# A change to a kernel

A Trainium2 kernel in raw Bass. Each change is traced through the code before it is run; then its result is given, and at the end why.

## The inputs

From the reference program:

~~~python
D_MODEL = 1024
BATCH = 1
SEQ = 512
DEPTH = 2
N_EVEN = (DEPTH + 1) // 2
N_ODD = DEPTH // 2
POOL_WINDOWS = (2, 4, 8, 16)
POOL_GROUPS = 4
POOL_WIDTH = D_MODEL // 2
POOL_GDIM = POOL_WIDTH // POOL_GROUPS
SGU_GROUPS = 4
SGU_WIDTH = D_MODEL // 2
SGU_GDIM = SGU_WIDTH // SGU_GROUPS
SGU_CHUNK = 128
EVEN_IN = POOL_WIDTH + 2 * SGU_WIDTH
EVEN_MIX = POOL_WIDTH + SGU_WIDTH
NSA_HEADS = 8
NSA_KV_GROUPS = 2
NSA_HPG = NSA_HEADS // NSA_KV_GROUPS
NSA_HEAD_DIM = 64
NSA_WIDTH = NSA_HEADS * NSA_HEAD_DIM
NSA_KV_WIDTH = NSA_KV_GROUPS * NSA_HEAD_DIM
CMP_BLOCK = 32
CMP_STRIDE = 16
CMP_HIDDEN = 128
SEL_BLOCK = 64
SEL_TOPK = 16
WINDOW = 512
Q_BLOCK = 128
FORCE_SCORE = 1.0e4
ROPE_THETA = 500000.0
ROPE_DIM = NSA_HEAD_DIM // 4
RET_HEADS = 4
RET_HEAD_DIM = 128
RET_WIDTH = RET_HEADS * RET_HEAD_DIM
RET_CHUNK = 128
RET_THETA = 10000.0
ODD_IN = NSA_WIDTH + 6 * NSA_KV_WIDTH + 3 * NSA_HEADS + 4 * RET_WIDTH
ODD_MIX = NSA_WIDTH + RET_WIDTH
NEG_INF = -1.0e30
SEG = 128
def setup_inputs(seed=0):
    out = dict(first_inputs(seed))
    for name, value in second_inputs(seed + 1).items():
        if name != "x":
            out[name + "_2"] = value
    return out
def setup_inputs(seed=0):
    import zlib
    import numpy as np
    out = dict(_drawn_inputs(seed))
    spreads = {}
    factors = {'ev_sgu_ln_b': 4.5,
     'od_cmp_k_pos': 8.0,
     'attn_norm_2': 3.878,
     'out_norm_dil_2': 5.611,
     'out_norm_fox_2': 5.974,
     'ffn_norm_2': 7.216,
     'b_router_group_2': 8.0,
     'b_router_expert_2': 8.0,
     'final_norm_2': 2.728}
    for name, (base, spread) in spreads.items():
        noise = np.random.default_rng([zlib.crc32(name.encode()), seed]).standard_normal(out[name].shape)
        drawn = base * np.exp(spread * noise) if base else spread * noise
        out[name] = __import__('jax').numpy.asarray(drawn.astype(out[name].dtype))
    for name, factor in factors.items():
        out[name] = (out[name] * factor).astype(out[name].dtype)
    return out
~~~

## The kernel

This version passes the check below. Parts that the changes do not touch are left out, as marked.

~~~python
import numpy as np
from contextlib import ExitStack
import concourse.bass as bass
from concourse import mybir
fp32 = mybir.dt.float32
fp32r = mybir.dt.float32r
bf16 = mybir.dt.bfloat16
i32 = mybir.dt.int32
ALU = mybir.AluOpType
ACT = mybir.ActivationFunctionType
AX = mybir.AxisListType
P = 128
# ... lines 13 to 37 left out
QA_, KA_, VA_, QF_, KF_, VF_, FP_ = 0, 512, 1024, 1536, 2048, 2560, 3072
TW = 640
class Chain:
    def __init__(self, eng, sem, base=0):
        self.eng, self.sem, self.n = eng, sem, base
# ... lines 43 to 47 left out
def program(nc, a, out):
# ... lines 49 to 52 left out
    with ctx:
# ... lines 54 to 72 left out
        ST = nc.alloc_sbuf_tensor_at("ST", [P, 2112], fp32, offset=ST_AT)
# ... lines 74 to 82 left out
        ident = sb("ident", [P, P])
# ... lines 84 to 91 left out
        PB = ctx.enter_context(nc.psum_tensor("PB", [P, 8, 512], fp32))
# ... lines 93 to 112 left out
        def split_chunk(eng, name, n, it=0):
            c, o = chunks[n], (n % 3) * WR
            raw, high = slice(o, o + c["words"]), slice(o + HW, o + HW + c["words"])
            if name == "act":
                eng.wait_ge(ring_full[n % 3], it * 32 + c["value"])
                nc.scalar.activation(RING_R[:, high], RING[:, raw], ACT.Copy).then_inc(s_whi, 1)
# ... lines 119 to 142 left out
        class Sig:
            def __init__(self, name, total):
                if name not in shared:
                    shared[name] = [sem(name), 0]
                self.sem, self.base = shared[name]
                shared[name][1] += total
            def at(self, v):
                return self.sem, v + self.base
        class Norm:
# ... lines 152 to 165 left out
            def squares(self, act, m):
# ... lines 167 to 170 left out
                for i, (c0, c1) in enumerate(self.parts):
# ... lines 172 to 177 left out
            def scale(self, act, m):
                if self.deferred:
                    return
                for i, (c0, c1) in enumerate(self.parts):
                    act.wait_ge(*self.rec.at(m * len(self.parts) + i + 1))
                    nc.scalar.activation(Y[:, m, c0:c1], self.src[:, m, c0:c1], ACT.Copy,
                                         scale=stat[:, 32 + 8 * i + m:33 + 8 * i + m]).then_inc(self.xn.sem, 1)
            def high(self, act, m):
                for u in (2 * m, 2 * m + 1):
                    act.wait_ge(*self.raw.at(u + 1))
                    nc.scalar.activation(self.place(HTH, u), RAW[:, u % 2, :].rearrange("p (a b) -> p a b", a=4),
                                         ACT.Copy).then_inc(self.hi.sem, 1)
# ... lines 190 to 223 left out
            def turn(self, pe, m):
                if self.deferred and self.src_by_tile:
                    pe.wait_ge(self.ready[0][m], 16)
                elif self.normed and not self.deferred:
# ... lines 228 to 230 left out
                for hf in range(2):
# ... lines 232 to 234 left out
                    for k in range(4):
                        t = nc.tensor.transpose(PB[:, u % 4, k * P:(k + 1) * P],
                                                (self.src if self.deferred else Y)[:, m, (4 * hf + k) * P:(4 * hf + k + 1) * P], ident[:])
# ... lines 238 to 240 left out
        class Proj:
            def __init__(self, name, norm, w, width, dst, fn, paired=None, order=None, banks=8):
                self.name, self.norm, self.dst, self.fn, self.paired, self.banks = name, norm, dst, fn, paired, banks
                self.cols = [(c, min(c + 512, width)) for c in range(0, width, 512)]
# ... lines 245 to 249 left out
                for j, (c0, c1) in enumerate(self.cols):
# ... lines 251 to 268 left out
            def pe(self, pe, between=None):
                for j, (c0, c1) in enumerate(self.cols):
# ... lines 271 to 292 left out
            def wait_cols(self, eng, n):
                for e in ("act", "dve"):
                    eng.wait_ge(*self.out[e].at(sum(w[0] == e for w in self.who[:MT * n])))
            def taken(self, eng, name, j, m, dst, src, func):
# ... lines 297 to 301 left out
                elif self.norm.deferred:
# ... lines 303 to 306 left out
            def take(self, eng, name, after=None, before=None):
                for j, (c0, c1) in enumerate(self.cols):
# ... lines 309 to 311 left out
                    for m in range(MT):
                        u = MT * j + m
                        e, func = self.fn(u)
                        if e != name:
                            continue
# ... lines 317 to 324 left out
            def take_steps(self, eng, name, steps):
                last = len(self.cols) - 1
                for j, (c0, c1) in enumerate(self.cols):
# ... lines 328 to 349 left out
        class Down:
# ... lines 351 to 423 left out
            def split_hidden(self, eng, name, j):
                f, o = self.ffn, 2 * (j % 4)
                z = Z[:, 2 * j * 512:(2 * j + 2) * 512].rearrange("p (a t) -> p a t", a=2)
                if name == "act":
                    eng.wait_ge(*f.hid.at(3 + 2 * j + 2))
                    eng.wait_ge(*(f.rows01.at(1) if j == 0 else f.um.at(FT) if j < 4 else self.free.at(j - 3)))
                    nc.scalar.activation(HTH[:, o:o + 2, :], z, ACT.Copy).then_inc(self.xhi.sem, 1)
# ... lines 431 to 693 left out
        def ev_gates(pe):
            pe.wait_ge(s_ev, 16 * 8)
            for g in range(4):
                t = nc.tensor.transpose(PB[:, 0, g * P:(g + 1) * P], sguW[:, g, :], ident[:])
# ... lines 698 to 729 left out
            def at(*calls):
                def go(pe):
                    for f, g in calls:
                        f(pe, g)
                return go
# ... lines 735 to 737 left out
        def ev_last_pe(pe):
            p_ev.wait_all(pe)
            for g in range(4):
                for i in range(MT):
                    t = nc.tensor.transpose(PB[:, 4 + g, i * P:(i + 1) * P], Ze[:, i, 512 + g * P:512 + (g + 1) * P], ident[:])
                t.then_inc(e_um.sem, 1)
        def even_act(act):
# ... lines 745 to 747 left out
            def diff(g):
# ... lines 749 to 751 left out
                nc.scalar.activation(diffT[:, g % 2, :], PB[:, 1 + g % 2, :], ACT.Copy).then_inc(e_ds.sem, 1)
            def pooled(g):
                act.wait_ge(*e_pm.at(g + 1))
                nc.scalar.activation(mixed[:, g, :], PB[:, 3, :], ACT.Copy, scale=pscale[:, g:g + 1]).then_inc(e_ya.sem, 1)
            def at(*calls):
                return lambda: [f(g) for f, g in calls]
# ... lines 758 to 762 left out
            for k in range(4):
                act.wait_ge(*e_ya.at(k + 1))
                nc.scalar.activation(HTH[:, k, :], mixed[:, k, :], ACT.Copy).then_inc(e_hi, 1)
            split_to(act, "act", d_ev.n0 + 2)
            for k in range(4, KT):
                act.wait_ge(*e_yb.at(k - 3))
                nc.scalar.activation(HTH[:, k, :], mixed[:, k, :], ACT.Copy).then_inc(e_hi, 1)
# ... lines 770 to 828 left out
        alt = lambda u: ("dve", None) if u % 2 == 0 else ("act", ACT.Copy)
# ... lines 830 to 932 left out
        def ret_pool_scaled(pool):
            for i, (rope, base) in enumerate(((RET_Q, RQ_), (RET_K, RK_))):
# ... lines 935 to 948 left out
        def ret_turn(pe, h):
# ... lines 950 to 955 left out
            for i, base in enumerate((RQ_, RK_)):
                for m in range(MT):
                    t = nc.tensor.transpose(PB[:, i, m * P:(m + 1) * P], Zo[:, m, base + h * RD:base + (h + 1) * RD], ident[:])
# ... lines 959 to 989 left out
        def ret_qT(h):
            nc.scalar.wait_ge(*t_mm.at(2 * h + 1))
            nc.scalar.activation(rqk_T[h % 2][0], PB[:, 0, :], ACT.Copy).then_inc(t_ev.sem, 1)
# ... lines 993 to 995 left out
        def ret_states(h):
            nc.scalar.wait_ge(*t_s.at(2 * h + 2))
            nc.scalar.activation(Rstate, PB[:, 3, 0:(MT - 1) * RD].rearrange("p (m d) -> p m d", d=RD), ACT.Copy).then_inc(r_st.sem, 1)
# ... lines 999 to 1002 left out
        def ret_taken(h):
            nc.scalar.wait_ge(*t_o.at(h + 1))
            nc.scalar.activation(ret_rows(h), PB[:, 2, :].rearrange("p (m d) -> p m d", m=MT), ACT.Copy).then_inc(r_oe.sem, 1)
# ... lines 1006 to 1048 left out
        PRn = [dead[s][:, 0:1024].rearrange("p (a n) -> p a n", a=2) for s in range(2)]
        PTn = [dead[2 + s][:, 0:1024].rearrange("p (a n) -> p a n", a=2) for s in range(2)]
        def turn_queries(pe, c):
# ... lines 1052 to 1059 left out
            for m in range(MT):
                t = nc.tensor.transpose(PB[:, c, m * P:(m + 1) * P], Zo[:, m, c * P:(c + 1) * P], ident[:])
            t.then_inc(a_qm, 1)
        def queries_act(c):
            nc.scalar.wait_ge(a_qm, c + 1)
            nc.scalar.activation(qTn[:, c, :], PB[:, c, :], ACT.Copy, scale=0.125).then_inc(a_qe, 1)
# ... lines 1066 to 1069 left out
        def turn_keys(pe):
            roped(pe, ROPE_KS)
            pe.wait_ge(c_b, 4)
            for r, base in enumerate((KS_, KW_)):
                for m in range(MT):
                    t = nc.tensor.transpose(PB[:, r, m * P:(m + 1) * P], Zo[:, m, base:base + P], ident[:])
# ... lines 1076 to 1080 left out
        def cmp_turn(pe, i):
# ... lines 1082 to 1087 left out
            for g in range(2):
                for m in range(MT):
                    rows = Zo[:, m, base + g * DH:base + (g + 1) * DH]
                    n = P if m < MT - 1 else P - 1
                    nc.tensor.transpose(PB[0:DH, g, m * P + 1:m * P + 1 + n], rows[0:n, :], ident[0:n, 0:n])
                    t = nc.tensor.matmul(PB[DH:P, g, m * P:(m + 1) * P], rows, ident[:], start=True, stop=True)
# ... lines 1094 to 1140 left out
            def at(*calls):
                def go(pe):
                    for f, x in calls:
                        f(pe, x)
                return go
# ... lines 1146 to 1201 left out
            def head2():
                ret_masked(2)
                ret_kT(3)
                ret_normed(0)
                ret_stats(1)
            def head3():
                rope_dve(dve, ch, 6, (ROPE_Q,), rtmp)
                ret_masked(3)
                ret_normed(1)
                ret_stats(2)
            def head3_out():
                queries_dve(1)
                ret_normed(2)
                ret_stats(3)
            p_od.take_steps(dve, "dve", {(1, 0): lambda: angles_dve(dve, ch), (2, 0): rope_kw_rq, (3, 0): rope_rk,
                                         (4, 0): rope_kc_ks, (4, 1, 1): lambda: cmp_blocks(1), (5, 0): lambda: (keys_dve(), first_head()),
                                         (5, 1, 1): head1, (5, 1, 3): head2, (6, 0): head3, (6, 1, 1): head3_out,
                                         (6, 1, 3): lambda: queries_dve(3)})
            ret_normed(3)
        NSA = [(c, i, r) for c in range(4) for i in range(MT) for r in range(2)]
        NU = len(NSA)
        Y_SEQ = [0, 4, 5, 1, 6, 7, 2, 3]
        RET_AT = {11: 4, 13: 5, 19: 6, 21: 7}
        OUT_AT = {9: 0, 17: 1, 25: 2}
        CMP_AT = {5: 0, 7: 1}
        SPLIT_AT = {14: 1, 22: 2}
        Pc = WK[:, 1024:2048].rearrange("p (a n) -> p a n", a=2)
        PTc = WK[:, 2048:3072].rearrange("p (a n) -> p a n", a=2)
        y_mm = sem("ret_yT_mm")
        y_hi = Sig("attn_y_high", KT)
        y_lo = Sig("attn_y_low", KT)
        a_cs = sem("cmp_attn_mm")
        a_ce = sem("cmp_exp")
        a_cr = sem("cmp_softmax_steps")
        a_cp = sem("cmp_PT")
        a_s = Sig("attn_scores", NU)
        a_mx = Sig("attn_max", 2 * NU)
        SLIDE = T + (MT - 1) * P
# ... lines 1240 to 1253 stand in the diff
                w = width(u)
                if u >= 2:
                    pe.wait_ge(*a_ex.at(2 * u - 2))
                for a in range(2):
                    h = slice(a * DH, (a + 1) * DH)
                    t = nc.tensor.matmul(PB[:, 2 * (u % 2) + a, 0:w], qTn[h, c, i * P:(i + 1) * P], kTn[h, r, 0:w],
                                         start=True, stop=True)
                t.then_inc(a_s.sem, 1)
# ... lines 1262 to 1269 stand in the diff
                q = slice(c * NQ, (c + 1) * NQ)
                for a in range(2):
                    t = nc.tensor.matmul(PB[a * DH:(a + 1) * DH, 6 + c % 2, :], vcc[q, a, :], PTc[q, a, :],
                                         start=(c > 0), stop=(c == 0))
                return t
            def values(u):
                c, i, r = NSA[u]
                if u % 8 == 0 and c:
# ... lines 1278 to 1285 stand in the diff
                        v0 = (VS_, VW_)[r] + a * DH
                        t = nc.tensor.matmul(PB[a * DH:(a + 1) * DH, 6 + c % 2, i * P:(i + 1) * P], Zo[:, b, v0:v0 + DH],
                                             PTn[u % 2][:, a, b * P:(b + 1) * P], start=False,
                                             stop=(c > 0 and u % 8 == 7 and b == nb - 1))
                if u % 8 == 7:
                    if c == 0:
                        t = cmp_values(0)
                    t.then_inc(a_o.sem, 1)
            def turn_cmp(a):
                pe.wait_ge(a_cr, 6 + a)
                for i in range(MT):
                    t = nc.tensor.transpose(PB[:, 7, i * P:(i + 1) * P], Pc[:, a, i * P:(i + 1) * P], ident[:])
                t.then_inc(a_cs, 1)
            def turn_ret(k, bank):
                pe.wait_ge(t_y, MT)
                pe.wait_ge(*y_lo.at(Y_SEQ.index(k)))
                for m in range(MT):
                    t = nc.tensor.transpose(PB[:, bank, m * P:(m + 1) * P], Y[:, m, k * P:(k + 1) * P], ident[:])
                t.then_inc(y_mm, 1)
            pe.wait_ge(a_qe, 2)
            pe.wait_ge(a_qd, 2)
            scores(0)
            scores(1)
            p_od.wait_all(pe)
            for a in range(2):
                nc.tensor.matmul(PB[:, 4 + a, :], ident_b[:], cmask_b[:].unsqueeze(2).to_broadcast([P, MT, 4, NQ]),
                                 start=True, stop=False)
            for i in range(MT):
                for c in range(4):
                    for a in range(2):
                        h = slice(a * DH, (a + 1) * DH)
                        t = nc.tensor.matmul(PB[:, 4 + a, (4 * i + c) * NQ:(4 * i + c + 1) * NQ], qTn[h, c, i * P:(i + 1) * P],
                                             kcT[h, :], start=False, stop=(i == MT - 1 and c == 3))
            t.then_inc(a_cs, 1)
            nc.tensor.matmul(PB[:, 6, :], zero_b[:], causal_b[:].unsqueeze(1).to_broadcast([P, MT, P]), start=True, stop=False)
            pe.wait_ge(a_cr, 2)
# ... lines 1322 to 1328 stand in the diff
                        pe.wait_ge(a_cp, 1)
                    turn_cmp(CMP_AT[u])
# ... lines 1331 to 1336 stand in the diff
        def y_low(dve, k, bank):
            dve.wait_ge(*y_hi.at(Y_SEQ.index(k) + 1))
            nc.vector.tensor_tensor(HTL[:, k, :], PB[:, bank, :], HTH[:, k, :].bitcast(fp32), ALU.subtract).then_inc(y_lo.sem, 1)
        def nsa_act(act):
            def exps(u):
                act.wait_ge(*a_mx.at(2 * u + 2))
                if u >= 2:
                    act.wait_ge(*a_t.at(2 * u - 2))
                for a in range(2):
                    nc.scalar.activation(PRn[u % 2][:, a, 0:width(u)], PB[:, 2 * (u % 2) + a, 0:width(u)], ACT.Exp,
                                         bias=nmax[:, u % 2, a:a + 1], scale=-1.0,
                                         accum_out=nden[:, u // 2 % 4, u % 2, a:a + 1]).then_inc(a_ex.sem, 1)
            exps(0)
            for u in range(NU):
                if u + 1 < NU:
                    exps(u + 1)
                if u == 1:
                    act.wait_ge(a_cr, 2)
                    nc.scalar.activation(WK[:, 1024:2048], WK[:, 1024:2048], ACT.Exp).then_inc(a_ce, 1)
                if u in CMP_AT:
                    act.wait_ge(a_cs, CMP_AT[u] + 2)
                    nc.scalar.activation(PTc[:, CMP_AT[u], :], PB[:, 7, :], ACT.Copy).then_inc(a_cp, 1)
                if u in OUT_AT:
                    act.wait_ge(*a_o.at(OUT_AT[u] + 1))
                    y_high(act, OUT_AT[u], 6 + OUT_AT[u] % 2)
                if u in RET_AT:
                    act.wait_ge(y_mm, RET_AT[u] - 3)
# ... lines 1364 to 1372 stand in the diff
            def maxima(u):
                dve.wait_ge(*a_s.at(u + 1))
                w, x = width(u), (MT - 1 - NSA[u][1]) * P
                for a in range(2):
                    s = PB[:, 2 * (u % 2) + a, 0:w]
                    nc.vector.tensor_tensor_reduce(s, s, slide[:, x:x + w], -1.0, 3.0e38, ALU.add, ALU.min, nmax[:, u % 2, a:a + 1]
                                                   ).then_inc(a_mx.sem, 1)
            def normed(u):
                dve.wait_ge(*a_ex.at(2 * u + 2))
                nc.vector.reciprocal(nosc[:, u % 4, 0:2], nden[:, u // 2 % 4, u % 2, :]).then_inc(a_r.sem, 1)
                dve.wait_ge(*a_r.at(u + 1))
                if width(u) > 2 * P:
                    rows_scaled(nc.vector, u, 0).then_inc(a_n0.sem, 1)
            dve.wait_ge(s_ret, 32)
            maxima(0)
            maxima(1)
            dve.wait_ge(a_cs, 1)
            cs = PB[:, 4:6, :].rearrange("p a (j n) -> p a j n", n=NQ)
            nc.vector.tensor_reduce(cmax[:], cs, AX.X, ALU.max, negate=True).then_inc(a_cr, 1)
            dve.wait_ge(a_cr, 1)
            dve.wait_ge(*t_gn.at(RH))
            nc.vector.tensor_tensor(Pc.rearrange("p a (j n) -> p a j n", n=NQ), cs,
                                    cmax[:].unsqueeze(3).to_broadcast([P, 2, 16, NQ]), ALU.add).then_inc(a_cr, 1)
            for u in range(NU):
                normed(u)
                if u + 2 < NU:
                    maxima(u + 2)
                if u == 2:
                    dve.wait_ge(a_ce, 1)
                    nc.vector.tensor_reduce(cden[:], Pc.rearrange("p a (j n) -> p a j n", n=NQ), AX.X, ALU.add).then_inc(a_cr, 1)
                    dve.wait_ge(a_cr, 3)
                    nc.vector.reciprocal(cden[:], cden[:]).then_inc(a_cr, 1)
                    dve.wait_ge(a_cr, 4)
                    dve.wait_ge(o_gate, 2)
                    nc.vector.tensor_tensor(cden[:], cden[:], cgate[:].rearrange("p a i c -> p a (i c)"), ALU.mult).then_inc(a_cr, 1)
                if u - 1 in OUT_AT:
                    y_low(dve, OUT_AT[u - 1], 6 + OUT_AT[u - 1] % 2)
                if u - 1 in RET_AT:
# ... lines 1411 to 1419 stand in the diff
            if a == 0 and width(u) > 2 * P:
                return a_n0.at(wide)
            return a_n1.at(2 * (u + 1) - wide - (1 if a == 0 else 0))
        def rows_scaled(eng, u, a):
            c, i, r = NSA[u]
            p = PRn[u % 2][:, a, 0:width(u)]
            g = 12 * a + 3 * c + 1 + r
            return eng.tensor_scalar(p, p, nosc[:, u % 4, a:a + 1], gate_s[:, i, g:g + 1], ALU.mult, ALU.mult)
        def nsa_pool(pool):
            for u in range(NU):
                pool.wait_ge(*a_r.at(u + 1))
                if width(u) <= 2 * P:
                    rows_scaled(nc.gpsimd, u, 0).then_inc(a_n1.sem, 1)
                rows_scaled(nc.gpsimd, u, 1).then_inc(a_n1.sem, 1)
                if u in (2, 4):
                    a = u // 2 - 1
                    pool.wait_ge(a_cr, 5)
                    p = Pc[:, a, :].rearrange("p (j n) -> p j n", n=NQ)
                    nc.gpsimd.tensor_tensor(p, p, cden[:, a, :].unsqueeze(2).to_broadcast([P, 16, NQ]), ALU.mult).then_inc(a_cr, 1)
                if 5 <= u < 5 + MT:
                    ret_gate_pool(pool, u - 5)
        def y_ready(eng, k):
            eng.wait_ge(*y_lo.at(Y_SEQ.index(k) + 1))
        d_od = Down("od_out", KT, a["od_w_out"][0], 2, y_ready, order=Y_SEQ, ready_m=lambda eng, m: eng.wait_ge(*y_lo.at(KT)))
        n4 = Norm("n4", X, d_od.ready(), [(0, D)], gain=3)
        f1 = GateUp("ffn1", n4, a["ffn_w_gate"][1], a["ffn_w_up"][1])
        d_f1 = Down("ffn1_down", FT, a["ffn_w_down"][1], 3, ffn=f1)
        n5 = Norm("n5", X, d_f1.ready(), [(0, D)], gain=4, deferred=True)
        Z2 = Z[:, 0:MT * W2].rearrange("p (m n) -> p m n", m=MT)
        Z2 = Z[:, 0:MT * W2].rearrange("p (m n) -> p m n", m=MT)
        turned_in = lambda base: [Z2[:, m, base:base + 512] for m in range(MT)]
        qk_T = [WK[:, 0:2048].rearrange("p (c t) -> p c t", c=4), turned_in(KA_), turned_in(QA_), turned_in(KF_)]
        kdT, qdT, kfT, qfT = [[t[:, c, :] for c in range(4)] if i == 0 else t for i, t in enumerate(qk_T)]
        T_SETS = [(KA_, kdT, 1.0), (QA_, qdT, 0.125), (KF_, kfT, 1.0), (QF_, qfT, 0.125)]
        PR2 = ST[:, 0:2048].rearrange("p (s a n) -> p s a n", s=2, a=2)
        PT2 = turned_in(QF_)
        PT2 = [[PT2[2 * s + a].rearrange("p (k n) -> p k n", k=4) for a in range(2)] for s in range(2)]
        JUNK = WK[:, 2048:3072]
        rb = sb("rb", [NH * 4, NH])
# ... lines 1459 to 1480 left out
        def forget_split_act():
            nc.scalar.wait_ge(s_2, 16 * 3)
            nc.scalar.wait_ge(b_dr, 16)
            nc.scalar.activation(fp_h, fp_raw, ACT.Copy).then_inc(g_w, 1)
# ... lines 1485 to 1497 left out
        def rstd_diagonals(pool):
            for m in range(MT):
                pool.wait_ge(*n5.rec.at(m + 1))
                nc.gpsimd.tensor_scalar(Y[:, 0, m * P:(m + 1) * P], ident[:], stat[:, 32 + m:33 + m], ones[:, 0:1],
# ... lines 1502 to 1505 left out
        def turn_pe(s):
            def go(pe):
# ... lines 1508 to 1513 left out
                for c in range(4):
                    for m in range(MT):
                        t = nc.tensor.transpose(PB[:, c, m * P:(m + 1) * P], Z2[:, m, base + c * P:base + (c + 1) * P], ident[:])
                    t.then_inc(q_mm2, 1)
            return go
        def turn_take(s):
            def go(eng):
                base, dst, scale = T_SETS[s]
                act = eng is nc.scalar
                for c in ((0, 2) if act else (1, 3)):
                    eng.wait_ge(q_mm2, 4 * s + c + 1)
                    if act:
                        nc.scalar.activation(dst[c], PB[:, c, :], ACT.Copy, scale=scale).then_inc(q_te["act"], 1)
# ... lines 1527 to 1540 left out
            ch.add(nc.vector.scalar_tensor_tensor(ltT, lfT, -1.0, lfT, ALU.mult, ALU.min))
            ch.add(nc.vector.tensor_scalar(lfT, lfT, 0.0, None, ALU.min))
            dve.wait_ge(g_ex, 2)
            ch.wait()
            ch.add(nc.vector.tensor_tensor(lfT, leT, lfT, ALU.subtract))
            dve.wait_ge(g_z, 1)
            ch.wait()
            ch.add(nc.vector.tensor_tensor_scan(ltT, lfT, lzT, 0.0, ALU.add, ALU.add))
        g_z = sem("forget_zeros")
        def forget_act():
            act = nc.scalar
            act.wait_ge(g_ch, 4)
            nc.scalar.activation(leT, ltT, ACT.Exp).then_inc(g_ex, 1)
            act.wait_ge(g_ex, 1)
            nc.scalar.activation(leT, leT, ACT.Ln, bias=1.0).then_inc(g_ex, 1)
        ohot = ST[0:NH * 4, 0:TW]
        brow = ST[0:NH, TW:2 * TW]
        badd = ST[0:NH, 2 * TW:3 * TW]
        def bias_pe(pe):
            pe.wait_ge(s_2, 16 * 3)
            pe.wait_ge(s_2b, 16 * 2)
            for k, (c0, c1) in enumerate(((0, 512), (512, TW))):
                t = nc.tensor.matmul(PB[0:NH, 2 + k, 0:c1 - c0], rb[:], ohot[:, c0:c1], start=True, stop=True)
            t.then_inc(b_mm, 1)
        s_2b = sem("bias_consts")
        def bias_dve(dve):
            dve.wait_ge(b_mm, 1)
            for k, (c0, c1) in enumerate(((0, 512), (512, TW))):
                nc.vector.tensor_tensor(brow[:, c0:c1], PB[0:NH, 2 + k, 0:c1 - c0], badd[:, c0:c1], ALU.add).then_inc(b_sb, 1)
        bias_raw = [GP[:].rearrange("p s n -> p (s n)").rearrange("p (h t) -> p h t", h=4), Y[:, :, 512:1024]]
        def load_bias(pool, half):
            src = bass.AP(bias_dram.tensor, half * 4 * TW, [[1, P], [TW, 4], [1, T]])
            pool.dma_start(bias_raw[half], src).then_inc(b_ld, 16)
        TWO = [(f, c, i) for f in range(2) for c in range(4) for i in range(MT)]
        NU2 = len(TWO)
        Y2_AT = {24: 0, 26: 1, 27: 2, 29: 3}
        tmin = sb("two_min", [P, 2, 2])
        tden = sb("two_den", [P, 4, 2])
        t_qk = Sig("attn_scores", NU2)
# ... lines 1580 to 1587 stand in the diff
        t_n1 = Sig("attn_rows_head1", NU2 + NU2 // 2)
        t_sq = Sig("norm_square", 2 * MT)
        t_st = Sig("norm_stats", 2)
        t_rs = Sig("norm_rstd", 2)
        t_acc = sem("two_squares_added")
        t_ss = sem("two_squares_mm")
        t_sc = sem("two_squares_taken")
        t_half = sem("two_dil_out_mm")
        t_hx = sem("two_dil_out_added")
        t_yh = Sig("attn_y_high", KT)
        t_yl = Sig("attn_y_low", KT)
        ACC = [JUNK[:, 0:512], WK[:, 0:512]]
        SQ = JUNK[:, 512:1024]
        SUMS_AT = 22
        def width2(u):
            return (TWO[u][2] + 1) * P
        def normed2_at(u, a):
            wide = sum(width2(v) > 2 * P for v in range(u + 1))
            if a == 0 and width2(u) > 2 * P:
                return t_n0.at(wide)
            return t_n1.at(2 * (u + 1) - wide - (1 if a == 0 else 0))
        def rows2_scaled(eng, u, a):
            p = PR2[:, u % 2, a, 0:width2(u)]
            return eng.tensor_scalar(p, p, tden[:, u % 4, a:a + 1], ones[:, 0:1], ALU.mult, ALU.mult)
        def sums_pe(pe, f, o):
            pe.wait_ge(t_acc, 3 * (f + 1))
            for m in range(MT):
                t = nc.tensor.matmul(o[:, m:m + 1], ACC[f][:, m * P:(m + 1) * P], ones[:, 0:1], start=True, stop=True)
            t.then_inc(t_ss, 1)
        def sums_dve(dve, f, o):
# ... lines 1618 to 1623 stand in the diff
                w = width2(u)
                q, k = ((qdT, kdT), (qfT, kfT))[f]
                if u >= 2:
                    pe.wait_ge(*t_ex.at(2 * u - 2))
                if u == SUMS_AT + 2:
                    sums_pe(pe, 0, DIL_SUMS)
                for a in range(2):
                    h = slice(a * DH, (a + 1) * DH)
                    t = nc.tensor.matmul(PB[:, 2 * (u % 2) + a, 0:w], q[c][h, i * P:(i + 1) * P], k[c][h, 0:w],
                                         start=True, stop=(f == 0))
                if f == 1:
                    for a in range(2):
                        t = nc.tensor.matmul(PB[:, 2 * (u % 2) + a, i * P:w], ident_b[:], causal_b[:], start=False, stop=True)
                t.then_inc(t_qk.sem, 1)
# ... lines 1638 to 1645 stand in the diff
                n = 4 * f + c
# ... lines 1647 to 1654 stand in the diff
                    for a in range(2):
                        t = nc.tensor.matmul(PB[a * DH:(a + 1) * DH, 6 + n % 2, i * P:(i + 1) * P],
                                             Z2[:, b, v0 + a * DH:v0 + (a + 1) * DH], PT2[u % 2][a][:, b, :],
                                             start=(b == 0), stop=(b == nb - 1))
                if i == MT - 1:
                    t.then_inc(t_out.sem, 1)
            p_2.wait_all(pe)
            turned_wait(pe, 4)
            scores(0)
            scores(1)
# ... lines 1665 to 1673 stand in the diff
            nc.scalar.activation(HTH[:, k, :], PB[:, 6 + k % 2, :], ACT.Copy, scale=gains[:, 5, k:k + 1]).then_inc(t_yh.sem, 1)
        def y2_low(dve, k):
            dve.wait_ge(*t_yh.at(k + 1))
            dve.wait_ge(*t_sq.at(k + 1))
            nc.vector.scalar_tensor_tensor(HTL[:, k, :], PB[:, 6 + k % 2, :], gains[:, 5, k:k + 1], HTH[:, k, :].bitcast(fp32),
                                           ALU.mult, ALU.subtract).then_inc(t_yl.sem, 1)
        def square2(act, k):
            f, c = k // 4, k % 4
            if k:
                act.wait_ge(t_acc, 3 * f + max(c - 1, 0))
            nc.scalar.activation(SQ if c else ACC[f], PB[:, 6 + k % 2, :], ACT.Square).then_inc(t_sq.sem, 1)
        def root2(act, half):
            act.wait_ge(t_sc, half + 1)
            nc.scalar.activation(stat[:, 24 + 4 * half:28 + 4 * half], stat[:, 8 + 4 * half:12 + 4 * half], ACT.Sqrt,
                                 bias=stat[:, 60:61], scale=1.0 / 512).then_inc(t_st.sem, 1)
        def rstd2(dve, half):
            dve.wait_ge(*t_st.at(half + 1))
            nc.vector.reciprocal(stat[:, 40 + 4 * half:44 + 4 * half], stat[:, 24 + 4 * half:28 + 4 * half]).then_inc(t_rs.sem, 1)
        def two_act(act):
            def exps(u):
                act.wait_ge(*t_mx.at(2 * u + 2))
                if u >= 2:
                    act.wait_ge(*t_tr.at(2 * u - 2))
                w = width2(u)
                for a in range(2):
                    nc.scalar.activation(PR2[:, u % 2, a, 0:w], PB[:, 2 * (u % 2) + a, 0:w], ACT.Exp,
                                         bias=tmin[:, u % 2, a:a + 1], scale=-1.0,
                                         accum_out=tden[:, u % 4, a:a + 1]).then_inc(t_ex.sem, 1)
            exps(0)
            for u in range(NU2):
                if u + 1 < NU2:
                    exps(u + 1)
                if u >= 5 and u % 4 == 1:
                    y2_high(act, u // 4 - 1)
# ... lines 1708 to 1716 stand in the diff
            root2(act, 0)
            root2(act, 1)
        def two_dve(dve):
            def maxima(u):
                f, c, i = TWO[u]
                w = width2(u)
                dve.wait_ge(*t_qk.at(u + 1))
                if u == SUMS_AT + 2:
                    sums_dve(dve, 0, DIL_SUMS)
                for a in range(2):
                    h = 2 * c + a
                    table = CK[h][:, 0:w] if f else bias_raw[h // 4][:, h % 4, w - 1::-1]
                    s = PB[:, 2 * (u % 2) + a, 0:w]
                    nc.vector.tensor_tensor_reduce(s, s, table, -1.0, 3.0e38, ALU.add, ALU.min, tmin[:, u % 2, a:a + 1]
                                                   ).then_inc(t_mx.sem, 1)
            def normed(u):
                dve.wait_ge(*t_ex.at(2 * u + 2))
                nc.vector.reciprocal(tden[:, u % 4, :], tden[:, u % 4, :]).then_inc(t_iv.sem, 1)
                if width2(u) > 2 * P:
                    dve.wait_ge(*t_iv.at(u + 1))
                    rows2_scaled(nc.vector, u, 0).then_inc(t_n0.sem, 1)
            dve.wait_ge(b_ld, 32)
            maxima(0)
            maxima(1)
            for u in range(NU2):
                normed(u)
                if u + 2 in (16, 24):
                    dve.wait_ge(g_ck, 16 * (u // 8))
                if u + 2 < NU2:
                    maxima(u + 2)
                if u >= 6 and u % 4 == 2:
# ... lines 1748 to 1756 stand in the diff
            rstd2(dve, 1)
        def two_pool(pool):
            def added(k):
                f, c = k // 4, k % 4
                if c:
                    pool.wait_ge(*t_sq.at(k + 1))
                    if c >= 2:
                        pool.wait_ge(t_acc, 3 * f + c - 1)
                    nc.gpsimd.tensor_tensor(ACC[f], ACC[f], SQ, ALU.add).then_inc(t_acc, 1)
            for u in range(NU2):
                pool.wait_ge(*t_iv.at(u + 1))
                if width2(u) <= 2 * P:
                    rows2_scaled(nc.gpsimd, u, 0).then_inc(t_n1.sem, 1)
                rows2_scaled(nc.gpsimd, u, 1).then_inc(t_n1.sem, 1)
                if u >= 6 and u % 4 == 2:
                    added(u // 4 - 1)
            added(KT - 1)
        def load_sums(sp, half):
            if half == 0:
                sp.wait_ge(g_dr, 16)
            else:
                sp.wait_ge(g_ck, 16)
                sp.wait_ge(*t_mx.at(NU2))
            src = bass.AP(c_dram.tensor, half * 4 * T, [[0, P], [T, 4], [1, T]])
            sp.dma_start(Y[:, :, half * 512:(half + 1) * 512], src).then_inc(g_ck, 16)
        d_2 = Down("out2", KT, a["w_out_2"][0], None, lambda eng, k: eng.wait_ge(*t_yl.at(k + 1)))
        chunks[d_2.n0 + 1]["done"] = t_half, MT
        n6 = Norm("n6", X, d_2.ready(), [(0, D)], rows=GP[:, 0, :], split=False)
        def out2_pe(pe):
            def tile(j, m, start, stop):
                wh, wl = [x.rearrange("p (k n) -> p k n", n=D) for x in parts(d_2.n0 + j)]
                for kk in range(2):
                    k, c = 2 * j + kk, slice(m * P, (m + 1) * P)
                    for hf in range(2):
                        w = slice(hf * 512, (hf + 1) * 512)
                        t = product(PB[:, 2 * m + hf, :], (HTH[:, k, c], HTL[:, k, c]), (wh[:, kk, w], wl[:, kk, w]),
                                    start=(start and kk == 0), stop=(stop and kk == 1))
                return t
# ... lines 1795 to 2040 left out
        step_of = {p: s for s, p in enumerate(pair_of)}
# ... lines 2042 to 2140 left out
        def moe_pe(pe):
            def turn_rows(s):
# ... lines 2143 to 2145 left out
                for hf in range(2):
                    for k in range(4):
                        t = nc.tensor.transpose(PB[:, hf, k * P:(k + 1) * P],
                                                Xg[:, s % 2, (4 * hf + k) * P:(4 * hf + k + 1) * P], ident[:])
# ... lines 2150 to 2160 left out
            def turn_hidden(s):
                pe.wait_ge(m_h, s + 1)
                for j in range(2):
                    t = nc.tensor.transpose(PB[:, 4 + s % 2, j * P:(j + 1) * P], Hh[:, s % 2, j * P:(j + 1) * P], ident[:])
                t.then_inc(m_ht, 1)
            def down(s):
# ... lines 2167 to 2169 left out
                else:
                    pe.wait_ge(m_wd[s % 2], 32 * sum(x % 3 != 2 for x in range(s % 2, s + 1, 2)))
# ... lines 2172 to 2242 left out
        def last_pool(pool):
# ... lines 2244 to 2246 left out
            for m in range(MT):
                for k, r in enumerate((R1, R2)):
# ... lines 2249 to 2284 left out
        def _(sp):
            sp.wait_ge(s_init, 1)
            sp.dma_start(ident[:], a["c_ident"]).then_inc(s_const, 16)
# ... lines 2288 to 2468 left out
def shape_constants():
# ... lines 2470 to 2473 left out
    for g, w in enumerate((2, 4, 8, 16)):
# ... lines 2475 to 2523 left out
~~~

## The check

Each version is built for the chip and then run in the instruction-level simulator with its race detector on. The run must end, and the outputs must be finite and agree with the reference within bounds. A version can fail by a data race, a semaphore race, a deadlock, NaN or inf, wrong values, a read of memory that it has not written, or a refusal by the build. The simulator fills memory that was never written with NaN and refuses most reads of bytes that still belong to an earlier tile.

## Change 1, to the kernel above

~~~diff
--- before.py
+++ after.py
@@ -1240,14 +1240,23 @@
         slide = WK[:, 0:SLIDE]
         a_ex = Sig("attn_exp", 2 * NU)
         a_t = Sig("attn_PT_mm", 2 * NU)
-        a_pa = Sig("attn_PT_head0", NU)
-        a_pb = Sig("attn_PT_head1", NU)
+        a_pa = Sig("attn_PT_head0", NU * 3 // 4)
+        a_pb = Sig("attn_PT_head1", NU * 3 // 4)
         a_o = Sig("attn_out_mm", 4)
         a_r = Sig("attn_scale", NU)
         a_n0 = Sig("attn_rows_head0", NU // 2)
         a_n1 = Sig("attn_rows_head1", NU + NU // 2)
         def width(u):
             return (NSA[u][1] + 1) * P
+        def narrow(w):
+            return w <= 2 * P
+        def turned_in_bank(u, w, a):
+            return PB[:, 4 + u % 2, 2 * P * a:2 * P * a + w] if narrow(w) else PB[:, 4 + a, 0:w]
+        def both_heads(u, w):
+            return PB[:, 4 + u % 2, :].rearrange("p (a n) -> p a n", a=2)[:, :, 0:w]
+        def copied_by(name, widths, u):
+            return sum(not narrow(w) or (v % 2 == 0) == (name == "act") for v, w in enumerate(widths[:u + 1]))
+        NSA_W = [width(u) for u in range(NU)]
         def nsa_pe(pe):
             def scores(u):
                 c, i, r = NSA[u]
@@ -1262,8 +1271,9 @@
             def turned(u):
                 for a in range(2):
                     pe.wait_ge(*normed_at(u, a))
+                    o = turned_in_bank(u, width(u), a)
                     for b in range(width(u) // P):
-                        t = nc.tensor.transpose(PB[:, 4 + a, b * P:(b + 1) * P], PRn[u % 2][:, a, b * P:(b + 1) * P], ident[:])
+                        t = nc.tensor.transpose(o[:, b * P:(b + 1) * P], PRn[u % 2][:, a, b * P:(b + 1) * P], ident[:])
                     t.then_inc(a_t.sem, 1)
             def cmp_values(c):
                 pe.wait_ge(a_cp, 2)
@@ -1278,8 +1288,8 @@
                     if c >= 2:
                         pe.wait_ge(*y_lo.at(3 * (c - 1)))
                     cmp_values(c)
-                pe.wait_ge(*a_pa.at(u + 1))
-                pe.wait_ge(*a_pb.at(u + 1))
+                pe.wait_ge(*a_pa.at(copied_by("act", NSA_W, u)))
+                pe.wait_ge(*a_pb.at(copied_by("dve", NSA_W, u)))
                 nb = width(u) // P
                 for b in range(nb):
                     for a in range(2):
@@ -1322,7 +1332,8 @@
             for u in range(NU):
                 if u + 2 < NU:
                     scores(u + 2)
-                if u >= 1:
+                both_narrow = u >= 1 and narrow(width(u)) and narrow(width(u - 1))
+                if u >= 1 and not both_narrow:
                     values(u - 1)
                 if u in CMP_AT:
                     if u == 7:
@@ -1331,6 +1342,8 @@
                 if u in RET_AT:
                     turn_ret(RET_AT[u], 6 if u < 16 else 7)
                 turned(u)
+                if both_narrow:
+                    values(u - 1)
             values(NU - 1)
         def y_high(act, k, bank):
             nc.scalar.activation(HTH[:, k, :], PB[:, bank, :], ACT.Copy).then_inc(y_hi.sem, 1)
@@ -1364,9 +1377,13 @@
                     y_high(act, RET_AT[u], 6 if u < 16 else 7)
                 if u in SPLIT_AT:
                     split_to(act, "act", d_od.n0 + SPLIT_AT[u])
-                act.wait_ge(*a_t.at(2 * u + 1))
                 w = width(u)
-                nc.scalar.activation(PTn[u % 2][:, 0, 0:w], PB[:, 4, 0:w], ACT.Copy).then_inc(a_pa.sem, 1)
+                if not narrow(w):
+                    act.wait_ge(*a_t.at(2 * u + 1))
+                    nc.scalar.activation(PTn[u % 2][:, 0, 0:w], turned_in_bank(u, w, 0), ACT.Copy).then_inc(a_pa.sem, 1)
+                elif u % 2 == 0:
+                    act.wait_ge(*a_t.at(2 * u + 2))
+                    nc.scalar.activation(PTn[u % 2][:, :, 0:w], both_heads(u, w), ACT.Copy).then_inc(a_pa.sem, 1)
             act.wait_ge(*a_o.at(4))
             y_high(act, 3, 7)
         def nsa_dve(dve):
@@ -1411,9 +1428,13 @@
                     y_low(dve, RET_AT[u - 1], 6 if u < 17 else 7)
                 if u - 1 in SPLIT_AT:
                     split_to(dve, "dve", d_od.n0 + SPLIT_AT[u - 1])
-                dve.wait_ge(*a_t.at(2 * u + 2))
                 w = width(u)
-                nc.vector.tensor_copy(PTn[u % 2][:, 1, 0:w], PB[:, 5, 0:w]).then_inc(a_pb.sem, 1)
+                if not narrow(w):
+                    dve.wait_ge(*a_t.at(2 * u + 2))
+                    nc.vector.tensor_copy(PTn[u % 2][:, 1, 0:w], turned_in_bank(u, w, 1)).then_inc(a_pb.sem, 1)
+                elif u % 2:
+                    dve.wait_ge(*a_t.at(2 * u + 2))
+                    nc.vector.tensor_copy(PTn[u % 2][:, :, 0:w], both_heads(u, w)).then_inc(a_pb.sem, 1)
             y_low(dve, 3, 7)
         def normed_at(u, a):
             wide = sum(width(v) > 2 * P for v in range(u + 1))
@@ -1580,8 +1601,8 @@
         t_mx = Sig("attn_max", 2 * NU2)
         t_ex = Sig("attn_exp", 2 * NU2)
         t_tr = Sig("attn_PT_mm", 2 * NU2)
-        t_pa = Sig("attn_PT_head0", NU2)
-        t_pb = Sig("attn_PT_head1", NU2)
+        t_pa = Sig("attn_PT_head0", NU2 * 3 // 4)
+        t_pb = Sig("attn_PT_head1", NU2 * 3 // 4)
         t_out = Sig("attn_out_mm", 8)
         t_iv = Sig("attn_scale", NU2)
         t_n0 = Sig("attn_rows_head0", NU2 // 2)
@@ -1618,6 +1639,7 @@
             dve.wait_ge(t_ss, f + 1)
             nc.vector.tensor_copy(stat[:, 8 + 4 * f:12 + 4 * f], o).then_inc(t_sc, 1)
         DIL_SUMS, FOX_SUMS = PB[:, 0, 508:512], PB[:, 6, 0:4]
+        TWO_W = [width2(u) for u in range(NU2)]
         def two_pe(pe):
             def scores(u):
                 f, c, i = TWO[u]
@@ -1638,8 +1660,9 @@
             def turned(u):
                 for a in range(2):
                     pe.wait_ge(*normed2_at(u, a))
+                    o = turned_in_bank(u, width2(u), a)
                     for b in range(width2(u) // P):
-                        t = nc.tensor.transpose(PB[:, 4 + a, b * P:(b + 1) * P], PR2[:, u % 2, a, b * P:(b + 1) * P], ident[:])
+                        t = nc.tensor.transpose(o[:, b * P:(b + 1) * P], PR2[:, u % 2, a, b * P:(b + 1) * P], ident[:])
                     t.then_inc(t_tr.sem, 1)
             def values(u):
                 f, c, i = TWO[u]
@@ -1647,8 +1670,8 @@
                 if i == 0 and n >= 2:
                     pe.wait_ge(*t_yl.at(n - 1))
                     pe.wait_ge(*t_sq.at(n - 1))
-                pe.wait_ge(*t_pa.at(u + 1))
-                pe.wait_ge(*t_pb.at(u + 1))
+                pe.wait_ge(*t_pa.at(copied_by("act", TWO_W, u)))
+                pe.wait_ge(*t_pb.at(copied_by("dve", TWO_W, u)))
                 v0 = (VA_, VF_)[f] + c * P
                 nb = width2(u) // P
                 for b in range(nb):
@@ -1665,9 +1688,12 @@
             for u in range(NU2):
                 if u + 2 < NU2:
                     scores(u + 2)
-                if u >= 1:
+                both_narrow = u >= 1 and narrow(width2(u)) and narrow(width2(u - 1))
+                if u >= 1 and not both_narrow:
                     values(u - 1)
                 turned(u)
+                if both_narrow:
+                    values(u - 1)
             values(NU2 - 1)
         def y2_high(act, k):
             act.wait_ge(*t_out.at(k + 1))
@@ -1708,9 +1734,16 @@
                     square2(act, u // 4 - 1)
                 if u == SUMS_AT + 1:
                     split_to(act, "act", d_2.n0 + 3)
-                act.wait_ge(*t_tr.at(2 * u + 1))
                 w = width2(u)
-                nc.scalar.activation(PT2[u % 2][0][:, 0:w // P, :].rearrange("p k n -> p (k n)"), PB[:, 4, 0:w], ACT.Copy
+                act.wait_ge(*t_tr.at(2 * u + (2 if narrow(w) else 1)))
+                if narrow(w) and u % 2:
+                    continue
+                if narrow(w):
+                    for a in range(2):
+                        t = nc.scalar.activation(PT2[u % 2][a][:, 0:w // P, :].rearrange("p k n -> p (k n)"), turned_in_bank(u, w, a), ACT.Copy)
+                    t.then_inc(t_pa.sem, 1)
+                    continue
+                nc.scalar.activation(PT2[u % 2][0][:, 0:w // P, :].rearrange("p k n -> p (k n)"), turned_in_bank(u, w, 0), ACT.Copy
                                      ).then_inc(t_pa.sem, 1)
             y2_high(act, KT - 1)
             square2(act, KT - 1)
@@ -1748,9 +1781,16 @@
                     y2_low(dve, u // 4 - 1)
                 if u == SUMS_AT + 2:
                     split_to(dve, "dve", d_2.n0 + 3)
+                w = width2(u)
+                if narrow(w) and u % 2 == 0:
+                    continue
                 dve.wait_ge(*t_tr.at(2 * u + 2))
-                w = width2(u)
-                nc.vector.tensor_copy(PT2[u % 2][1][:, 0:w // P, :].rearrange("p k n -> p (k n)"), PB[:, 5, 0:w]).then_inc(t_pb.sem, 1)
+                if narrow(w):
+                    for a in range(2):
+                        t = nc.vector.tensor_copy(PT2[u % 2][a][:, 0:w // P, :].rearrange("p k n -> p (k n)"), turned_in_bank(u, w, a))
+                    t.then_inc(t_pb.sem, 1)
+                    continue
+                nc.vector.tensor_copy(PT2[u % 2][1][:, 0:w // P, :].rearrange("p k n -> p (k n)"), turned_in_bank(u, w, 1)).then_inc(t_pb.sem, 1)
             y2_low(dve, KT - 1)
             rstd2(dve, 0)
             sums_dve(dve, 1, FOX_SUMS)
~~~

### Trace

1. The hunks in order.
- `a_pa`, `a_pb`: totals go from `NU` to `NU * 3 // 4`. This sets the bases of the shared semaphores for `t_pa` and `t_pb`.
- New helpers `narrow`, `turned_in_bank`, `both_heads`, `copied_by`, `NSA_W`. A narrow step (w ≤ 256) puts both heads in bank `4 + u % 2`, at columns 0 and 256.
- NSA `turned`: transposes write `turned_in_bank`.
- NSA `values`: waits use `copied_by`.
- NSA PE loop: `values(u - 1)` moves after `turned(u)` when both steps are narrow.
- `nsa_act`, `nsa_dve`: a narrow even step is copied whole by ACT, a narrow odd step by DVE.
- `t_pa`, `t_pb` totals, `TWO_W`, and the same edits in `two_pe`, `two_act`, `two_dve`. A narrow step is copied by two instructions, and only the last increments.

2. Widths and totals. `PB[:, 7, i * P:(i + 1) * P]` over `range(MT)` and SEQ 512 give MT = 4. NSA has NU = 32 with i = u // 2 % 4, so the widths per group of eight are 128,128,256,256,384,384,512,512. ACT increments at u = 0,2,4,5,6,7 and DVE at 1,3,4,5,6,7, six each per group, 24 in all = 32·3//4. TWO has NU2 = 32 with i = u % 4 and widths 128,256,384,512. ACT increments at 0,2,3 and DVE at 1,2,3, which gives 24 each. The totals match, so the base 24 for `t_pa` and `t_pb` is right.

3. Wait values. NSA (act, dve) for u = 0..8: (1,0),(1,1),(2,1),(2,2),(3,3),(4,4),(5,5),(6,6),(7,6); u = 31 gives (24,24). TWO for u = 0..4: (1,0),(1,1),(2,2),(3,3),(4,3). Each semaphore has one incrementing engine, and every value is reached. A wait for 0 is met at once; in TWO the same wait is for 24+0, reached in the NSA phase. `values(u)` therefore covers every copy of steps ≤ u on both engines.

4. Banks 4 and 5 in NSA: can a transpose overwrite a bank still being copied? `both_narrow` holds at u % 8 in {1,2,3}.
- `turned(0)` writes bank 4, after `pe.wait_ge(a_cr, 2)`. That wait covers DVE's read of `cs = PB[:, 4:6, :]`, so `turned(1)` into bank 5 is covered too.
- `turned(1)` writes bank 5 while ACT may copy bank 4: different banks. Then `values(0)` waits for ACT copy 0.
- `turned(2)` writes bank 4, after `values(0)`. Then `values(1)` waits for DVE copy 1.
- `turned(3)` writes bank 5, after `values(1)`.
- u = 4 is wide, so `values(3)` with (2,2) precedes `turned(4)` on both banks.
- u = 8: step 7 is wide, so `values(7)` with (6,6) comes first. `turned(9)` writes bank 5 with those waits behind it.

The narrow copies wait for `a_t.at(2 * u + 2)`, both heads done, so no engine reads a bank while PE writes its other half. A wide ACT copy reads bank 4 at 2u+1 while PE writes bank 5.

5. The same for TWO. `both_narrow` holds at u % 4 == 1. `turned(1)` writes bank 5 while ACT reads bank 4. Step 2 is wide: `values(1)` waits (1,1) first. Step 4 follows `values(3)`. `turned(5)` writes bank 5, last read by DVE copy 3, which `values(3)` covered. No bank is shared in flight.

6. `PTn[u % 2]`: can a copy overwrite the buffer while `values(u - 2)` reads it? Copy u waits on `a_t` from `turned(u)`. `values(u - 2)` is issued in trip u−1, before or after `turned(u - 1)`, and always before `turned(u)`. The Trainium skill, "PSUM — Partial Sum Buffer", states that matmuls start and complete in program order, so the increment on the last transpose covers those reads. Write after write across engines: NSA copy 8 on ACT writes head 1 of slot 0, last written by DVE copy 6. The chain is DVE copy 6 → `a_pb` → `values(6)` → `turned(8)` → `a_t` → ACT. In TWO, `values(1)` and `values(3)` give the same chain for `PT2`.

7. Moved `values` against special steps.
- The moved calls in NSA are `values` of steps with u % 8 in {0,1,2}.
- `CMP_AT` 5 and 7, `RET_AT` 13 and 21: the order is unchanged.
- `RET_AT` 11 and 19 have u % 8 = 3, so `turn_ret` now precedes `values(10)` and `values(18)`.
- At u = 11, `turn_ret(4, 6)` writes bank 6 and `values(10)` (c = 1) writes bank 7. At u = 19, `turn_ret(6, 7)` writes bank 7 and `values(18)` (c = 2) writes bank 6. The banks differ, so the written bits of the open group are untouched.
- Bank 6 is free through `y_lo.at(Y_SEQ.index(4))` = 1, the low part of output 0. Bank 7 is free through index(6) = 4, output 1.

8. Deadlock? `turn_ret` at 11 needs y_lo 1, issued by DVE at u = 10 after `normed(10)` and `maxima(12)`. Those need `scores(12)` from trip 10 and `exps(10)`, which needs `turned(8)`, plus `y_high` at ACT u = 9, which needs `a_o` 1 from `values(7)`. None needs `values(10)`. At 19, y_lo 4 comes at DVE u = 18 and needs `a_o` 2 from `values(15)` in trip 16. `values(16)` now follows `turned(17)` and waits y_lo 3, issued at DVE u = 14. `turned(u)` needs `normed(u)`, which DVE issues after copy u−1 and that needs only `turned(u - 1)`. ACT issues `exps(u + 1)` in trip u, waiting on `turned(u - 1)`. In TWO, `values(8)` follows `turned(9)` and waits `t_yl` 1 (DVE u = 6) and `t_sq` 1 (ACT u = 5). All of these lie earlier, so there is no cycle.

9. Dropped waits. DVE skips `a_t` on narrow even steps, and NSA ACT skips it on narrow odd steps. Do later accesses lean on them? `exps` keeps its own `a_t.at(2 * u - 2)`. `rows_scaled` follows `a_ex`. `nosc[:, u % 4]`, rewritten by `normed(u)`, was read by Pool for step u−4. The order runs Pool → `turned(u - 4)` → `scores(u)` in trip u−2 → `a_s` → DVE. `nmax` is ordered through `scores` waiting on `a_ex`. `tden[:, u % 4]` is written by `exps(u)` after `turned(u - 2)`, past Pool's read for u−4. `y_low` has its own wait on `y_hi`. Each holds without the dropped wait.

10. The paired copies in TWO increment only on the second. Both read one bank on one engine and write different rows of `Z2`. The Trainium skill, "PSUM — Partial Sum Buffer", gives the ScalarE and VectorE queues as strict FIFO; it does not say in words that completion is in order. The two copies go through one such queue, so the increment on the second is taken to cover the first.

11. Shapes and data. `both_heads` is [P,2,w] with stride 256, and `PTn[u % 2][:, :, 0:w]` is [P,2,w] with stride 512. Columns 0:w and 256:256+w are exactly those `turned` wrote, all within one bank of 512 for w ≤ 256. Each copy has one PSUM input on ACT or DVE. The dtypes of `dead` and `Z` are in lines left out; both engines already wrote these tensors.

12. Weighing. Counts and bases agree, the bank reuse is closed by `values` waits, and no cycle appears. The riskiest new access is `turned(u)` issued ahead of `values(u - 1)`. It is closed by the alternation `PB[:, 4 + u % 2, ...]` together with the `copied_by` waits of `values(u - 2)`. The remaining doubt is the unsignalled first copy of step 10, which would show as a data race. The forecast is a pass.

Verdict before the run: it passes the check (chance of passing: 82 in 100).

### Result

The version passed the check. It also gave the right result on a Trainium2 chip.

## Why change 1 passed

A near version failed with a data race:

~~~text
PsumBankConflict: PSUM bank conflict (core 0): Activation READ(PB) and the earlier PE WRITE(PB) both use PSUM bank 4, partitions 0-31, and nothing orders them: the earlier instruction is PE instruction #3239 and engine Activation is only synchronized with PE instructions through #3238.
Prior Instruction I-7347 :  PE Matmult wait:S[attn_rows_head1]>=2 out=[dt.float32@PB_set+2304:[[4096, 128], [1, 128]]] in=[dt.float32@ident_set:[[128, 128], [1, 128]], dt.float32@Z_set+1816:[[13408, 128], [1, 128]]] start_tensor_calc=True stop_tensor_calc=True is_transpose=True tile_size=(128, 128) tile_position=(0, 0)  update:S[attn_PT_mm]++1
[cut]
~~~

From that version to this one (the hunks that bear on the fault; 5 others are left out):

~~~diff
--- before.py
+++ after.py
@@ -1253,4 +1253,9 @@
         def turned_in_bank(u, w, a):
             return PB[:, 4 + u % 2, 2 * P * a:2 * P * a + w] if narrow(w) else PB[:, 4 + a, 0:w]
+        def both_heads(u, w):
+            return PB[:, 4 + u % 2, :].rearrange("p (a n) -> p a n", a=2)[:, :, 0:w]
+        def copied_by(name, widths, u):
+            return sum(not narrow(w) or (v % 2 == 0) == (name == "act") for v, w in enumerate(widths[:u + 1]))
+        NSA_W = [width(u) for u in range(NU)]
         def nsa_pe(pe):
             def scores(u):
@@ -1373,7 +1378,11 @@
                 if u in SPLIT_AT:
                     split_to(act, "act", d_od.n0 + SPLIT_AT[u])
-                act.wait_ge(*a_t.at(2 * u + 1))
                 w = width(u)
-                nc.scalar.activation(PTn[u % 2][:, 0, 0:w], turned_in_bank(u, w, 0), ACT.Copy).then_inc(a_pa.sem, 1)
+                if not narrow(w):
+                    act.wait_ge(*a_t.at(2 * u + 1))
+                    nc.scalar.activation(PTn[u % 2][:, 0, 0:w], turned_in_bank(u, w, 0), ACT.Copy).then_inc(a_pa.sem, 1)
+                elif u % 2 == 0:
+                    act.wait_ge(*a_t.at(2 * u + 2))
+                    nc.scalar.activation(PTn[u % 2][:, :, 0:w], both_heads(u, w), ACT.Copy).then_inc(a_pa.sem, 1)
             act.wait_ge(*a_o.at(4))
             y_high(act, 3, 7)
@@ -1420,7 +1429,11 @@
                 if u - 1 in SPLIT_AT:
                     split_to(dve, "dve", d_od.n0 + SPLIT_AT[u - 1])
-                dve.wait_ge(*a_t.at(2 * u + 2))
                 w = width(u)
-                nc.vector.tensor_copy(PTn[u % 2][:, 1, 0:w], turned_in_bank(u, w, 1)).then_inc(a_pb.sem, 1)
+                if not narrow(w):
+                    dve.wait_ge(*a_t.at(2 * u + 2))
+                    nc.vector.tensor_copy(PTn[u % 2][:, 1, 0:w], turned_in_bank(u, w, 1)).then_inc(a_pb.sem, 1)
+                elif u % 2:
+                    dve.wait_ge(*a_t.at(2 * u + 2))
+                    nc.vector.tensor_copy(PTn[u % 2][:, :, 0:w], both_heads(u, w)).then_inc(a_pb.sem, 1)
             y_low(dve, 3, 7)
         def normed_at(u, a):
@@ -1721,6 +1735,13 @@
                 if u == SUMS_AT + 1:
                     split_to(act, "act", d_2.n0 + 3)
-                act.wait_ge(*t_tr.at(2 * u + 1))
                 w = width2(u)
+                act.wait_ge(*t_tr.at(2 * u + (2 if narrow(w) else 1)))
+                if narrow(w) and u % 2:
+                    continue
+                if narrow(w):
+                    for a in range(2):
+                        t = nc.scalar.activation(PT2[u % 2][a][:, 0:w // P, :].rearrange("p k n -> p (k n)"), turned_in_bank(u, w, a), ACT.Copy)
+                    t.then_inc(t_pa.sem, 1)
+                    continue
                 nc.scalar.activation(PT2[u % 2][0][:, 0:w // P, :].rearrange("p k n -> p (k n)"), turned_in_bank(u, w, 0), ACT.Copy
                                      ).then_inc(t_pa.sem, 1)
@@ -1761,6 +1782,13 @@
                 if u == SUMS_AT + 2:
                     split_to(dve, "dve", d_2.n0 + 3)
+                w = width2(u)
+                if narrow(w) and u % 2 == 0:
+                    continue
                 dve.wait_ge(*t_tr.at(2 * u + 2))
-                w = width2(u)
+                if narrow(w):
+                    for a in range(2):
+                        t = nc.vector.tensor_copy(PT2[u % 2][a][:, 0:w // P, :].rearrange("p k n -> p (k n)"), turned_in_bank(u, w, a))
+                    t.then_inc(t_pb.sem, 1)
+                    continue
                 nc.vector.tensor_copy(PT2[u % 2][1][:, 0:w // P, :].rearrange("p k n -> p (k n)"), turned_in_bank(u, w, 1)).then_inc(t_pb.sem, 1)
             y2_low(dve, KT - 1)
~~~

The change holds because each narrow step gives its PSUM bank to one reader, and only after PE has finished writing it. `turned_in_bank` puts both heads in `PB[:, 4 + u % 2, ...]`, at columns 0 and 256. The deciding rule comes from the Trainium skill, "PSUM — Partial Sum Buffer": two engines on one bank and quadrant collide even on disjoint columns, so the guard goes by bank. The message applies the same rule.

The near version kept `act.wait_ge(*a_t.at(2 * u + 1))` for narrow steps. That wait covers head 0's transposes only. In the passing kernel it was enough, since head 1 went to `PB[:, 4 + a, ...]`, bank 5. The message's PE write I-7347 lands at `PB_set+2304` = 4·512 + 256, head 1 in bank 4. It waits on `attn_rows_head1` ≥ 2, the value `normed_at(0, 1)` gives. ACT was synchronized only through #3238, the PE instruction just before that write, and the PT copy is the only read of bank 4 printed in `nsa_act`, so the reader is the head 0 copy of NSA step 0.

Here the narrow copy waits `a_t.at(2 * u + 2)`, and a single engine copies `both_heads(u, w)`. This also removes ACT and DVE reading one bank together, a conflict that the printed message does not report. Reuse of the bank is closed by the `copied_by` waits in `values(u - 2)` when steps u − 1 and u are both narrow, and in `values(u - 1)` otherwise, with totals 24 = 32·3//4.

The trace in hindsight. Step 4 decided it: narrow copies wait for `a_t.at(2 * u + 2)`, the wait the near version lacked on ACT. The totals of 24 and the wait pairs in steps 2 and 3 recount correctly. Step 10 rested on a guess about in-order completion of the two paired copies. The race detector accepted the single increment and the chip gave the right result, which does not establish completion order on the chip in general. Step 11 rested on left-out dtypes, which the build accepted. Step 2 inferred MT = 4 from the printed indices.

To carry over. When two outputs are packed into one PSUM bank, check that every reader waits for the last PE write to that bank, not only to its own columns, and that a single engine reads the bank at a time. When increments become conditional, recount the semaphore totals and wait values.
